# A change to a kernel

A Trainium2 kernel in Tile. Each change is traced through the code before it is run; then its result is given, and at the end why.

## The inputs

From the reference program:

~~~python
D_MODEL = 1024
BATCH = 1
SEQ = 256
DEPTH = 2
HEAD_DIM = 64
N_HEADS_A = 8
N_KV_A = 2
HPG_A = N_HEADS_A // N_KV_A
N_HEADS_B = 8
N_HEADS = N_HEADS_A + N_HEADS_B
WIDTH_A = N_HEADS_A * HEAD_DIM
WIDTH_B = N_HEADS_B * HEAD_DIM
MIX_WIDTH = WIDTH_A + WIDTH_B
KV_A = N_KV_A * HEAD_DIM
IN_SPLITS = (WIDTH_A, KV_A, KV_A, KV_A, KV_A, KV_A, KV_A, N_HEADS_A * 3, WIDTH_B, WIDTH_B, WIDTH_B)
IN_WIDTH = sum(IN_SPLITS)
CMP_LEN = 32
CMP_STRIDE = 16
CMP_HIDDEN = 256
SEL_BLOCK = 64
SEL_TOPK = 16
WIN_A = 512
NSA_QBLOCK = 64
DIL_PAIRS = ((128, 1), (512, 4), (2048, 16))
N_BUCKETS = 32
MAX_DISTANCE = 2048
D_FF = 2816
N_EXPERTS = 8
TOP_K = 2
D_FF_EXPERT = 3584
MOE_CHUNK = 256
RMS_EPS = 1e-6
NEG = -1e30
SCALE = HEAD_DIM ** -0.5
kernel_name = 'hymba_nsa_dilated_moe_trunk'
_drawn_inputs = setup_inputs
def setup_inputs(seed: int = 0) -> dict:
    key = jax.random.key(seed)
    k = jax.random.split(key, 24)
    n_dense = (DEPTH + 1) // 2
    n_moe = DEPTH // 2
    def nrm(kk, shape, scale):
        return jax.random.normal(kk, shape, jnp.float32) * scale
    def gain(kk, shape):
        return 1.0 + 0.02 * jax.random.normal(kk, shape, jnp.float32)
    return {
        'x': nrm(k[0], (BATCH, SEQ, D_MODEL), 1.0),
        'rel_bias': nrm(k[1], (N_BUCKETS, N_HEADS), 0.5),
        'attn_norm': gain(k[2], (DEPTH, D_MODEL)),
        'w_in': nrm(k[3], (DEPTH, D_MODEL, IN_WIDTH), D_MODEL ** -0.5),
        'nsa_q_norm': gain(k[4], (DEPTH, HEAD_DIM)),
        'nsa_k_norm': gain(k[5], (DEPTH, 3, HEAD_DIM)),
        'cmp_pos': nrm(k[6], (DEPTH, 2, CMP_LEN, HEAD_DIM), 0.1),
        'cmp_w1': nrm(k[7], (DEPTH, 2, CMP_LEN * HEAD_DIM, CMP_HIDDEN), (CMP_LEN * HEAD_DIM) ** -0.5),
        'cmp_b1': nrm(k[8], (DEPTH, 2, CMP_HIDDEN), 0.01),
        'cmp_w2': nrm(k[9], (DEPTH, 2, CMP_HIDDEN, HEAD_DIM), CMP_HIDDEN ** -0.5),
        'dil_q_norm': gain(k[10], (DEPTH, HEAD_DIM)),
        'dil_k_norm': gain(k[11], (DEPTH, HEAD_DIM)),
        'out_norm': gain(k[12], (DEPTH, MIX_WIDTH)),
        'w_out': nrm(k[13], (DEPTH, MIX_WIDTH, D_MODEL), MIX_WIDTH ** -0.5),
        'ffn_norm': gain(k[14], (DEPTH, D_MODEL)),
        'ffn_w_gate': nrm(k[15], (n_dense, D_MODEL, D_FF), D_MODEL ** -0.5),
        'ffn_w_up': nrm(k[16], (n_dense, D_MODEL, D_FF), D_MODEL ** -0.5),
        'ffn_w_down': nrm(k[17], (n_dense, D_FF, D_MODEL), D_FF ** -0.5),
        'router_w': nrm(k[18], (n_moe, D_MODEL, N_EXPERTS), D_MODEL ** -0.5),
        'exp_w_gate': nrm(k[19], (n_moe, N_EXPERTS, D_MODEL, D_FF_EXPERT), D_MODEL ** -0.5),
        'exp_w_up': nrm(k[20], (n_moe, N_EXPERTS, D_MODEL, D_FF_EXPERT), D_MODEL ** -0.5),
        'exp_w_down': nrm(k[21], (n_moe, N_EXPERTS, D_FF_EXPERT, D_MODEL), D_FF_EXPERT ** -0.5),
    }
def setup_inputs(seed=0):
    import zlib
    import numpy as np
    out = dict(_drawn_inputs(seed))
    spreads = {}
    factors = {'nsa_k_norm': 3.559, 'cmp_b1': 3.361, 'dil_q_norm': 2.712, 'dil_k_norm': 3.335}
    for name, (base, spread) in spreads.items():
        noise = np.random.default_rng([zlib.crc32(name.encode()), seed]).standard_normal(out[name].shape)
        drawn = base * np.exp(spread * noise) if base else spread * noise
        out[name] = jnp.asarray(drawn.astype(out[name].dtype))
    for name, factor in factors.items():
        out[name] = (out[name] * factor).astype(out[name].dtype)
    return out
~~~

## The kernel

This version passes the check below. Parts that the changes do not touch are left out, as marked.

~~~python
import math
from contextlib import ExitStack
import numpy as np
import concourse.bass as bass
import concourse.tile as tile
from concourse import mybir
from concourse._compat import with_exitstack
F32 = mybir.dt.float32
F32R = mybir.dt.float32r
BF16 = mybir.dt.bfloat16
I32 = mybir.dt.int32
U32 = mybir.dt.uint32
# ... lines 13 to 17 left out
S = 256
NT = 2
D = 1024
KD = 8
L = 2
HD = 64
DFF = 2816
KFF = DFF // 128
NE = 8
FE = 3584
EPS = 1e-6
BIG = 1e30
NCMP = 15
W_A = 1304
GELU_C = math.sqrt(2.0 / math.pi)
C_ID, C_TRI, C_IOTA, C_BDM, C_VALID, C_END = 0, 128, 256, 386, 394, 396
R_AN, R_FN, R_ON, R_POS, R_B1, R_END = 0, 16, 32, 48, 112, 120
W1_AFTER = 0
MM, TR, ACC = 3, 2, 2
COMPRESS_FIRST = False
# ... lines 38 to 44 stand in the diff
        self.nc, self.specs, self.plain = nc, specs, plain
        self.raw_pool, self.part_pool = raw_pool, part_pool
        self.n_raw, self.n_part = n_raw, n_part
        self.raw = {}
        self.spare = {}
        self.ready = []
        self.loaded = self.used = 0
    def load(self, upto):
        while self.loaded < min(upto, len(self.specs)):
            src, nk, w = self.specs[self.loaded]
            if self.loaded in self.spare:
                t = self.raw_pool.tile([128, 2048], F32, name="raw", tag=self.spare[self.loaded])
            else:
                t = self.raw_pool.tile([128, 2048], F32, name="raw", tag="raw", bufs=self.n_raw)
            self.nc.sync.dma_start(out=t[:, :nk * w].rearrange("p (k w) -> p k w", w=w), in_=src)
            self.raw[self.loaded] = t
            self.loaded += 1
    def take_raw(self, i):
        self.load(i + 1)
        _, nk, w = self.specs[i]
        return self.raw.pop(i)[:, :nk * w].rearrange("p (k w) -> p k w", w=w)
    def next_raw(self):
# ... lines 67 to 69 left out
        _, nk, w = self.specs[self.used]
        self.used += 1
        return raw, nk, w
# ... lines 73 to 75 left out
    def take(self):
        raw, nk, w = self.next_raw()
        out = []
        step = max(1, 1024 // w // 2 * 2)
        for k in range(0, nk, step):
            m = min(step, nk - k)
            src = raw[:, k:k + m, :].rearrange("p k w -> p (k w)")
            hi = self.part_pool.tile([128, 1024], F32R, name="whi", tag="whi", bufs=self.n_part)
            lo = self.part_pool.tile([128, 1024], F32R, name="wlo", tag="wlo", bufs=self.n_part)
            self.parts(src, hi[:, :m * w], lo[:, :m * w])
            out += [(hi[:, i * w:(i + 1) * w], lo[:, i * w:(i + 1) * w]) for i in range(m)]
        return out
class Flow:
# ... lines 89 to 93 left out
    def hi(self):
        ws = self.ws
        if ws.used < len(ws.specs):
            raw, nk, w = ws.next_raw()
            src = raw.rearrange("p k w -> p (k w)")
            hi = self.pool.tile([128, 2048], F32R, name="whi", tag="ehi", bufs=N_HI)
            ws.nc.scalar.activation(hi, src, AF.Copy)
            self.his.append((src, hi, nk, w))
    def lo(self):
        if self.his:
            src, hi, nk, w = self.his.pop(0)
            lo = self.pool.tile([128, 2048], F32R, name="wlo", tag="elo", bufs=N_LO)
            self.ws.nc.vector.tensor_tensor(out=lo, in0=src, in1=hi.bitcast(F32), op=ALU.subtract)
            self.full.append([(hi[:, i * w:(i + 1) * w], lo[:, i * w:(i + 1) * w]) for i in range(nk)])
            self.freed += 1
            self.ws.load(self.freed + self.deep)
    def take(self):
        return self.full.pop(0)
@with_exitstack
def trunk_kernel(ctx: ExitStack, tc: tile.TileContext, T: dict, out: bass.AP):
# ... lines 114 to 116 left out
    main = ctx.enter_context(tc.tile_pool(name="main", bufs=1))
    ps = ctx.enter_context(tc.tile_pool(name="ps", bufs=2, space=PSUM))
    dram = ctx.enter_context(tc.tile_pool(name="dram", bufs=1, space=DRAM))
    def bank(tag, bufs, name):
        return ps.tile([128, 512], F32, name=name, tag=tag, bufs=bufs)
    def mm_bank(name):
        return bank("mm", MM, name)
    def tr_bank(name):
        return bank("tr", TR, name)
    def cmp_bank(name):
        return bank("cmp", 1, name)
    def acc_bank(name):
        return bank("acc", ACC, name)
    BANKS_A = (tr_bank,)
    BANKS_B = (tr_bank, cmp_bank)
    specs, plain, w1_at = [], set(), []
    def cols(w, k0, nk, c0, cw):
        specs.append((w[k0 * 128:(k0 + nk) * 128, c0:c0 + cw].rearrange("(k p) f -> p k f", p=128), nk, cw))
    def rows(w, r0, nk):
        specs.append((w[r0 * 128:(r0 + nk) * 128, :].rearrange("(k p) f -> p k f", p=128), nk, D))
# ... lines 137 to 143 stand in the diff
            cols(w, 0, 4, c0, cw)
            cols(w, 4, 4, c0, cw)
        for i, (c0, cw) in enumerate(B_CHUNKS):
            cols(w, 0, 4, W_A + c0, cw)
            cols(w, 4, 4, W_A + c0, cw)
            if i == W1_AFTER:
                w1_at.append(len(specs))
                for q in range(2):
                    for v in range(2):
                        cols(T["cmp_w1"][l, v], q * 8, 8, 0, 256)
                        plain.add(len(specs) - 1)
        w = T["w_out"][l]
        for k0 in (0, 4):
            for c0 in (0, 512):
                cols(w, k0, 4, c0, 512)
        if l % 2 == 0:
            for c0, cw in FFN_CHUNKS:
                for w in (T["ffn_w_gate"][l // 2], T["ffn_w_up"][l // 2]):
                    cols(w, 0, 4, c0, cw)
                    cols(w, 4, 4, c0, cw)
            for c0 in (0, 512):
                for k0 in range(0, KFF, 4):
                    cols(T["ffn_w_down"][l // 2], k0, min(4, KFF - k0), c0, 512)
        else:
            seq = [(e, c) for e in range(NE) for c in range(len(MOE_CHUNKS))]
            first = len(specs)
# ... lines 170 to 185 stand in the diff
    sp.dma_start(out=vec0, in_=T["attn_norm"].rearrange("l (k p) -> (l k) p", p=128))
    cc = const.tile([128, C_END], F32, name="cc")
    sp.dma_start(out=cc, in_=T["c_pack"])
    for c in range(2):
        for t in range(NT):
            f = slice(c * 512, (c + 1) * 512)
            sp.dma_start(out=h[t][:, f], in_=T["x"][0, t * 128:(t + 1) * 128, f])
        ws.load(c + 1)
    ws.load(4)
    ident = cc[:, C_ID:C_ID + 128]
    tri = cc[:, C_TRI:C_TRI + 128]
    iota = cc[:, C_IOTA:C_IOTA + NE]
    slot = cc[:, C_IOTA + 1:C_IOTA + 129]
    bdm = cc[:, C_BDM:C_BDM + 8]
    valid = cc[:, C_VALID:C_VALID + 1]
    def columns(vec, name):
        n = vec.shape[0]
        b = tr_bank(name)
        pe.transpose(b[:, :n], vec, ident[:n, :n])
# ... lines 205 to 211 left out
    def gain(row, l, k):
        return column(row + l * KD + k)
    def late_constants():
        vec1 = const.tile([R_END - R_FN, 128], F32, name="vec1")
        for row, end, v in ((R_FN, R_ON, T["ffn_norm"].rearrange("l (k p) -> (l k) p", p=128)),
                            (R_ON, R_POS, T["out_norm"].rearrange("l (k p) -> (l k) p", p=128)),
                            (R_POS, R_B1, T["cmp_pos"].rearrange("l v (q r) d -> (l v q) (r d)", r=2)),
                            (R_B1, R_END, T["cmp_b1"].rearrange("l v (u p) -> (l v u) p", p=128))):
# ... lines 220 to 222 left out
        for r in range(2):
            pool.dma_start(out=vec2[0:2, r], in_=T["nsa_q_norm"])
            pool.dma_start(out=vec2[2:8, r], in_=T["nsa_k_norm"].rearrange("l b d -> (l b) d"))
            pool.dma_start(out=vec2[8:10, r], in_=T["dil_q_norm"])
            pool.dma_start(out=vec2[10:12, r], in_=T["dil_k_norm"])
        relb = const.tile([32, 16], F32, name="relb")
        pool.dma_start(out=relb, in_=T["rel_bias"])
        w2 = const.tile([128, L * 2, 2, HD], F32, name="w2")
        pool.dma_start(out=w2, in_=T["cmp_w2"].rearrange("l v (u p) d -> p (l v) u d", p=128))
        wr = const.tile([128, KD, NE], F32, name="wr")
        pool.dma_start(out=wr, in_=T["router_w"][0].rearrange("(k p) e -> p k e", p=128))
        tv2 = tr_bank("tv2")
        pe.transpose(tv2[:, :12], vec2.rearrange("p r d -> p (r d)"), ident[:12, :12])
# ... lines 236 to 238 left out
        dve.tensor_scalar(out=qg, in0=hg, scalar1=-(HD ** -0.5), scalar2=None, op0=ALU.mult)
# ... lines 240 to 242 left out
    before = const.tile([128, 128], BF16, name="before")
    dve.tensor_copy(before, tri)
    scr = dram.tile([16, 512], F32, name="scr")
    def bias_rows(apool):
        oh = apool.tile([32, 512], F32, name="oh", tag="ns", bufs=2)
        pool.dma_start(out=oh, in_=T["c_onehot"])
        cn = apool.tile([16, 512], F32, name="cn", tag="ns", bufs=2)
        pool.dma_start(out=cn, in_=T["c_neg"])
# ... lines 251 to 253 left out
        dve.scalar_tensor_tensor(out=rv, in0=b[0:16, :], scalar=-1.0, in1=cn, op0=ALU.mult, op1=ALU.add)
        sp.dma_start(out=scr, in_=rv)
    def rsqrt(ms, shape, name):
        y = main.tile(shape, F32, name=f"y_{name}", tag="rs_y_" + name, bufs=2)
        w = main.tile(shape, F32, name=f"w_{name}", tag="rs_w_" + name)
        ish = main.tile(shape, I32, name=f"i_{name}", tag="rs_i_" + name)
        dve.tensor_single_scalar(out=ish, in_=ms.bitcast(I32), scalar=1, op=ALU.logical_shift_right)
        dve.tensor_scalar(out=y.bitcast(I32), in0=ish, scalar1=-1.0, scalar2=float(0x5f3759df),
                          op0=ALU.mult, op1=ALU.add)
        for _ in range(3):
            dve.tensor_tensor(out=w, in0=y, in1=y, op=ALU.mult)
            dve.scalar_tensor_tensor(out=w, in0=w, scalar=-0.5, in1=ms, op0=ALU.mult, op1=ALU.mult)
            dve.scalar_tensor_tensor(out=y, in0=w, scalar=1.5, in1=y, op0=ALU.add, op1=ALU.mult)
        return y
    def mean_eps(ss, shape, n, name):
        ms = main.tile(shape, F32, name=f"ms_{name}", tag="rs_m_" + name, bufs=2)
        dve.tensor_scalar(out=ms, in0=ss, scalar1=1.0 / n, scalar2=EPS, op0=ALU.mult, op1=ALU.add)
        return ms
    def row_rstd(src, n, name):
        ss = main.tile([128, NT], F32, name="ss", tag="ss_" + name, bufs=2)
        for t in range(NT):
            junk = main.tile([128, D], BF16, name="junk", tag="junk")
            act.activation(junk[:, :n], src[t], AF.Square, accum_out=ss[:, t:t + 1])
        return rsqrt(mean_eps(ss, [128, NT], n, name), [128, NT], name)
    def split_psum(hi, lo, src, scale=None):
        if scale is None:
            act.activation(hi, src, AF.Copy)
            dve.tensor_tensor(out=lo, in0=src, in1=hi.bitcast(F32), op=ALU.subtract)
        else:
            act.activation(hi, src, AF.Copy, scale=scale)
            dve.scalar_tensor_tensor(out=lo, in0=src, scalar=scale, in1=hi.bitcast(F32),
                                     op0=ALU.mult, op1=ALU.subtract)
    def transpose_split(src, row, l, hi, lo, ks):
        for i in range(0, len(ks), 2):
            b = tr_bank("ut").rearrange("p (k t) -> p k t", k=2)
            for j in range(2):
                c = (i + j) * 128
                for t in range(NT):
                    pe.transpose(b[:, j, t * 128:(t + 1) * 128], src[t][:, c:c + 128], ident)
            for j in range(2):
                split_psum(hi[:, i + j, :], lo[:, i + j, :], b[:, j, :], gain(row, l, ks[i + j]))
    def lift(row, l, c0, cw, hi, lo):
        ks = range(c0 // 128, (c0 + cw) // 128)
        k = slice(ks[0], ks[-1] + 1)
        transpose_split([h[t][:, c0:c0 + cw] for t in range(NT)], row, l, hi[:, k, :], lo[:, k, :], ks)
    def turn_h(c0, cw, ht):
        for k in range(c0 // 128, (c0 + cw) // 128, 2):
            b = tr_bank("ut")
            for j in range(2):
                for t in range(NT):
                    pe.transpose(b[:, j * S + t * 128:j * S + (t + 1) * 128], h[t][:, (k + j) * 128:(k + j + 1) * 128],
                                 ident)
            dst = ht[:, k:k + 2, :].rearrange("p k t -> p (k t)")
# ... lines 307 to 310 left out
    def residual(c0, cw, y, scale=None):
        for t in range(NT):
            f = h[t][:, c0:c0 + cw]
            if scale is None:
                dve.tensor_tensor(out=f, in0=y[t], in1=f, op=ALU.add)
            else:
                dve.scalar_tensor_tensor(out=f, in0=y[t], scalar=scale[:, t:t + 1], in1=f, op0=ALU.mult, op1=ALU.add)
    def parts():
        hi = main.tile([128, KD, S], F32R, name="uhi", tag="uhi")
        lo = main.tile([128, KD, S], F32R, name="ulo", tag="ulo")
# ... lines 321 to 323 left out
    def out_banks(bank, cw):
        if cw == 512:
            return [bank("y") for _ in range(NT)]
        b = bank("y")
        return [b[:, t * cw:(t + 1) * cw] for t in range(NT)]
    def product3(dst, xh, xl, wh, wl, first, last):
        pe.matmul(dst, xh, wh, start=first, stop=False)
        pe.matmul(dst, xl, wh, start=False, stop=False)
        pe.matmul(dst, xh, wl, start=False, stop=last)
    def dense(dst, hi, lo, cw):
        for half in range(2):
            for k, (wh, wl) in enumerate(ws.take(), half * 4):
                for t in range(NT):
                    c = slice(t * 128, (t + 1) * 128)
                    product3(dst[t][:, :cw], hi[:, k, c], lo[:, k, c], wh, wl, k == 0, k == KD - 1)
    def attention(l, apool, hi, lo, following):
        ta = [main.tile([128, 4, 384], F32, name=f"ta{g}", tag=f"x{g}") for g in range(2)]
        tb = main.tile([128, 8, 256], F32, name="tb", tag="x3")
# ... lines 342 to 351 left out
        def back_to_front(tbl, hd, x0, n, step=1):
            last = tbl.shape[-1] - 1 - x0
            return tbl[:, hd, last:(last - n * step if last >= n * step else None):-step]
        rs = row_rstd(h, D, "h")
        qv = main.tile([128, 2, NT, 512], F32, name="qv", tag="x7")
        qa, vb = qv[:, 0], qv[:, 1]
        pa = main.tile([128, NT, W_A - 512], F32, name="pa", tag="x6")
        pb = main.tile([128, NT, 1024], F32, name="pb", tag="x5")
        def project(c0, cw, off=0):
            dst = [mm_bank("pj") for _ in range(NT)]
            dense(dst, hi, lo, cw)
            return dst
        def evacuate(dst, pj, c0, cw):
            for t in range(NT):
                act.activation(pj[:, t, c0:c0 + cw], dst[t][:, :cw], AF.Copy, scale=rs[:, t:t + 1])
        def head_rstd(src, n, name, scale=None):
            ss = apool.tile([128, NT, n], F32, name="hss", tag="hss_" + name)
            for t in range(NT):
                sq = apool.tile([128, 512], F32, name="sq", tag="sq", bufs=SQ)
                for i, v in enumerate(src[t]):
                    w = v.shape[-1]
                    act.activation(sq[:, i * w:(i + 1) * w], v, AF.Square,
                                   scale=1.0 if scale is None else scale[:, t:t + 1])
                dve.tensor_reduce(out=ss[:, t, :], in_=sq[:, :n * HD].rearrange("p (n d) -> p n d", d=HD),
                                  axis=AX.X, op=ALU.add)
            r = rsqrt(mean_eps(ss, [128, NT, n], HD, name), [128, NT, n], name)
            if scale is not None:
                dve.tensor_tensor(out=r, in0=r, in1=scale.unsqueeze(2).to_broadcast([128, NT, n]), op=ALU.mult)
            return r
        def norm_heads(dst, pj, c0, name, paired=False):
            r = head_rstd([[dst[t]] for t in range(NT)], 8, name, rs)
            for t in range(NT):
                o = pj[:, t, c0:c0 + 512]
                if paired:
                    dve.tensor_tensor(out=o.rearrange("p (i g d) -> p g i d", g=2, d=HD),
                                      in0=dst[t].rearrange("p (g i d) -> p g i d", g=2, d=HD),
                                      in1=r[:, t, :].rearrange("p (g i) -> p g i", g=2).unsqueeze(3)
                                      .to_broadcast([128, 2, 4, HD]), op=ALU.mult)
                else:
                    dve.tensor_tensor(out=o.rearrange("p (i d) -> p i d", d=HD),
                                      in0=dst[t].rearrange("p (i d) -> p i d", d=HD),
                                      in1=r[:, t, :].unsqueeze(2).to_broadcast([128, 8, HD]), op=ALU.mult)
        def norm_keys():
            k = [[pa[:, t, 256:384], pa[:, t, 512:640]] for t in range(NT)]
            r = head_rstd(k, 4, "ka")
            for t in range(NT):
                for i in range(2):
                    v = k[t][i].rearrange("p (n d) -> p n d", d=HD)
                    dve.tensor_tensor(out=v, in0=v, in1=r[:, t, 2 * i:2 * i + 2].unsqueeze(2)
                                      .to_broadcast([128, 2, HD]), op=ALU.mult)
        def heads_t(dst, pj, c0, n, scale):
            for i in range(0, n, 2):
                m = min(2, n - i)
                b = tr_bank("ht")
                for j in range(m):
                    for t in range(NT):
                        c = c0 + (i + j) * 128
                        pe.transpose(b[:, j * S + t * 128:j * S + (t + 1) * 128], pj[:, t, c:c + 128], ident)
                if isinstance(dst, tuple):
                    hi, lo = [d[:, i:i + m, :].rearrange("p i t -> p (i t)") for d in dst]
                    split_psum(hi, lo, b[:, :m * S], scale)
                else:
                    act.activation(dst[:, i:i + m, :].rearrange("p i t -> p (i t)"), b[:, :m * S], AF.Copy, scale=scale)
        def branch(units, t, scores, vpj, tbl, banks):
# ... lines 416 to 418 left out
            def front(u, k):
# ... lines 420 to 423 left out
                for i, (hd, _, _, den) in enumerate(u):
                    c = slice(i * J, (i + 1) * J)
                    dve.tensor_tensor_reduce(ns[:, c], b[:, c], back_to_front(tbl[hd // 4], hd % 4, x0, J), 1.0, 3.0e38,
                                             ALU.add, ALU.min, mn[:, i:i + 1])
# ... lines 428 to 445 left out
            for k, u in enumerate(units):
                _, ns = front(u, k)
# ... lines 448 to 600 left out
        def group_b(ob):
            qkt = main.tile([128, 8, S], F32, name="qktb", tag="x4")
# ... lines 603 to 605 left out
            for t in range(NT):
# ... lines 607 to 610 left out
                def scores(b, u):
                    for i, (hd, _, _, _) in enumerate(u):
# ... lines 613 to 621 left out
                dve.tensor_tensor(out=ob[:, t, :].rearrange("p (i d) -> p i d", d=HD),
                                  in0=o.rearrange("p (i d) -> p i d", d=HD),
                                  in1=rd.unsqueeze(2).to_broadcast([128, 8, HD]), op=ALU.mult)
        def w_out(oh, ol, scale, banks, after=None):
            for c in range(2):
                w = ws.take()
                for g0, cw in column_groups(c, after is not None):
                    y = out_banks(banks[c], cw)
                    g = slice(g0, g0 + cw)
                    for t in range(NT):
                        s = slice(t * 128, (t + 1) * 128)
                        for k, (wh, wl) in enumerate(w):
                            product3(y[t], oh[:, k, s], ol[:, k, s], wh[:, g], wl[:, g], k == 0, k == 3)
                    residual(c * 512 + g0, cw, y, scale)
# ... lines 636 to 644 left out
        po = main.tile([128, 8, S], F32R, name="po", tag="uhi")
# ... lines 646 to 649 left out
        pob = main.tile([128, 8, S], F32R, name="pob", tag="x4")
        transpose_split([ob[:, t, :] for t in range(NT)], R_ON, l, pob[:, 0:4], pob[:, 4:8], range(4, 8))
        w_out(po[:, 0:4], po[:, 4:8], ra, (mm_bank, mm_bank))
        rb = row_rstd([ob[:, t, :] for t in range(NT)], 512, "ob")
        nxt, after = following()
        w_out(pob[:, 0:4], pob[:, 4:8], rb, (mm_bank, acc_bank), after)
        return nxt
    def ffn(l, hi, lo):
        rs = row_rstd(h, D, "h")
        th, tl = [[main.tile([128, 8, S], F32R, name=name, tag=f"x{x0 + i}") for i in range(3)]
                  for name, x0 in (("th", 1), ("tl", 4))]
        def turn(c0, cw, hc):
            for f in range(0, cw // 128, 2):
                b = tr_bank("fT")
                for j in range(2):
                    for t in range(NT):
                        pe.transpose(b[:, j * S + t * 128:j * S + (t + 1) * 128],
                                     hc[:, t, (f + j) * 128:(f + j + 1) * 128], ident)
                i, k = divmod(c0 // 128 + f, 8)
                split_psum(th[i][:, k:k + 2, :].rearrange("p k t -> p (k t)"),
                           tl[i][:, k:k + 2, :].rearrange("p k t -> p (k t)"), b)
        for i, (c0, cw) in enumerate(FFN_CHUNKS):
            gh = main.tile([128, 2, NT, 512], F32, name="gh", tag=("x0", "x7")[i % 2])
            sg, hc = gh[:, 0], gh[:, 1]
            gb = [mm_bank("fg") for _ in range(NT)]
            dense(gb, hi, lo, cw)
            for t in range(NT):
                act.activation(sg[:, t, :cw], gb[t][:, :cw], AF.Silu, scale=rs[:, t:t + 1])
            ub = [acc_bank("fu") for _ in range(NT)]
            dense(ub, hi, lo, cw)
            for t in range(NT):
                dve.scalar_tensor_tensor(out=hc[:, t, :cw], in0=ub[t][:, :cw], scalar=rs[:, t:t + 1],
                                         in1=sg[:, t, :cw], op0=ALU.mult, op1=ALU.mult)
            turn(c0, cw, hc)
        hi, lo = parts()
        for c, bank in enumerate((mm_bank, acc_bank)):
            y = [bank("y") for _ in range(NT)]
            for k in range(KFF):
                if k % 4 == 0:
                    w = ws.take()
# ... lines 690 to 695 left out
    def moe(l, mpool, ht, hg):
        wg = mpool.tile([128, KD, NE], F32, name="wg")
        dve.tensor_tensor(out=wg, in0=wr, in1=column(R_FN + l * KD, KD).unsqueeze(2).to_broadcast([128, KD, NE]), op=ALU.mult)
        lb = [mm_bank("lg")[:, 0:NE] for _ in range(NT)]
        for k in range(KD):
            for t in range(NT):
                pe.matmul(lb[t], ht[:, k, t * 128:(t + 1) * 128], wg[:, k, :], start=(k == 0), stop=(k == KD - 1))
        mx = mpool.tile([128, NT, 8], F32, name="mx")
        ix = mpool.tile([128, NT, 8], U32, name="ix")
# ... lines 705 to 707 left out
        fx = mpool.tile([128, NT, 8], F32, name="fx")
        dve.tensor_copy(fx, ix)
        ie = iota.unsqueeze(1).to_broadcast([128, NT, NE])
        def per_expert(v):
            return v.unsqueeze(2).to_broadcast([128, NT, NE])
        one = [mpool.tile([128, NT, NE], F32, name=f"one{i}") for i in range(2)]
        sel = mpool.tile([128, NT, NE], BF16, name="sel")
        for i in range(2):
            dve.tensor_tensor(out=one[i], in0=ie, in1=per_expert(fx[:, :, i]), op=ALU.is_equal)
        dve.tensor_tensor(out=sel, in0=one[0], in1=one[1], op=ALU.add)
        rb = tr_bank("rk")
        pe.matmul(rb[:, 0:NE], before, sel[:, 0, :], start=True, stop=True)
        pe.matmul(rb[:, NE:2 * NE], ones, sel[:, 0, :], start=True, stop=False)
        pe.matmul(rb[:, NE:2 * NE], before, sel[:, 1, :], start=False, stop=True)
        pos = mpool.tile([128, NT, NE], F32, name="pos")
        dve.scalar_tensor_tensor(out=pos, in0=rb[:, 0:2 * NE].rearrange("p (t e) -> p t e", t=NT), scalar=1.0, in1=sel,
                                 op0=ALU.add, op1=ALU.mult)
        cb = tr_bank("count")
        for t in range(NT):
            pe.matmul(cb[:, 0:NE], ones, sel[:, t, :], start=(t == 0), stop=(t == NT - 1))
        few = mpool.tile([128, NE], F32, name="few")
        dve.tensor_scalar(out=few, in0=cb[:, 0:NE], scalar1=64.0, scalar2=None, op0=ALU.is_le)
        number = mpool.tile([128, NE], I32, name="number")
        dve.tensor_copy(number, cb[:, 0:NE])
        most = mpool.tile([128, 1], F32, name="most")
        dve.tensor_reduce(out=most, in_=cb[:, 0:NE], axis=AX.X, op=ALU.max)
# ... lines 734 to 736 left out
        both = mpool.tile([128, 128], F32, name="both")
        for i in range(2):
            dve.tensor_tensor(out=both[:, i * 64:(i + 1) * 64], in0=ident[:, 0:64], in1=ident[:, 64:128], op=ALU.add)
        rs = row_rstd(h, D, "h")
        def slots(e):
            so = mpool.tile([128, NT, 128], F32, name="so", tag="so", bufs=2)
            own = so[:, 0, :]
            dve.scalar_tensor_tensor(out=own, in0=again, scalar=few[:, e:e + 1], in1=slot, op0=ALU.mult, op1=ALU.add)
# ... lines 745 to 747 left out
            x = main.tile([128, KD, 2, 128], F32R, name="xe", tag=("ulo", "uhi")[e % 2])
            held[e] = [so, x]
        def gather(e, k):
            so, x = held[e][:2]
            b = tr_bank("ga")
            for j in range(4):
                f = slice((k + j) * 128, (k + j + 1) * 128)
                for t in range(NT):
                    pe.matmul(b[:, j * 128:(j + 1) * 128], hg[:, t, f], so[:, t, :], start=(t == 0), stop=(t == NT - 1))
            return x[:, k:k + 4], b
        def upper(x, b):
            act.activation(x[:, :, 0, :], b.rearrange("p (k t) -> p k t", k=4), AF.Copy)
        def lower(x, b):
            dve.tensor_tensor(out=x[:, :, 1, :], in0=b.rearrange("p (k t) -> p k t", k=4),
                              in1=x[:, :, 0, :].bitcast(F32), op=ALU.subtract)
        def rstd_of(e):
            so = held[e][0]
            b = tr_bank("rl")
            for t in range(NT):
                pe.matmul(b[:, 0:1], so[:, t, :], rs[:, t:t + 1], start=(t == 0), stop=(t == NT - 1))
            rl = mpool.tile([128, 1], F32, name="rl", tag="rl", bufs=2)
            dve.tensor_copy(rl, b[:, 0:1])
            held[e] += rl, pe.value_load(number[0:1, e:e + 1], min_val=0, max_val=S)
        held = {}
        slots(0)
        for k in (0, 4):
            x = gather(0, k)
            upper(*x)
            lower(*x)
        rstd_of(0)
        gt = mpool.tile([128, 2, NT], F32, name="gt")
        dve.tensor_tensor(out=gt[:, 1, :], in0=mx[:, :, 1], in1=mx[:, :, 0], op=ALU.subtract)
        dve.tensor_tensor(out=gt[:, 1, :], in0=gt[:, 1, :], in1=rs, op=ALU.mult)
        act.activation(gt[:, 1, :], gt[:, 1, :], AF.Exp)
        dve.tensor_scalar(out=gt[:, 0, :], in0=gt[:, 1, :], scalar1=1.0, scalar2=None, op0=ALU.add)
        dve.reciprocal(out=gt[:, 0, :], in_=gt[:, 0, :])
        dve.tensor_tensor(out=gt[:, 1, :], in0=gt[:, 1, :], in1=gt[:, 0, :], op=ALU.mult)
        gte = mpool.tile([128, NT, NE], F32, name="gte")
        for i in range(2):
            dve.tensor_tensor(out=one[i], in0=one[i], in1=per_expert(gt[:, i, :]), op=ALU.mult)
        dve.tensor_tensor(out=gte, in0=one[0], in1=one[1], op=ALU.add)
        def place(e):
            so = held[e][0]
            b = tr_bank("pl")
            for t in range(NT):
                pe.transpose(b[:, t * 128:(t + 1) * 128], so[:, t, :], ident)
            for t in range(NT):
                pe.matmul(b[:, 256:257], so[:, t, :], gte[:, t, e:e + 1], start=(t == 0), stop=(t == NT - 1))
            st = mpool.tile([128, S], F32R, name="st", tag="st", bufs=3)
            act.activation(st, b[:, 0:256], AF.Copy)
            gs = mpool.tile([128, 1], F32, name="gs", tag="gs", bufs=2)
            dve.tensor_copy(gs, b[:, 256:257])
            return st, gs
        flag = mpool.tile([128, 1], I32, name="flag")
        dve.tensor_scalar(out=flag, in0=most, scalar1=-128.0, scalar2=0.0, op0=ALU.add, op1=ALU.max)
        over = nc.values_load(flag[0:1, 0:1], min_val=0, max_val=128)
        acc = [mpool.tile([128, D], F32, name=f"acc{t}") for t in range(NT)]
# ... lines 805 to 807 left out
            with cond.Else():
                few()
        HI, LO, MIX = slice(0, 128), slice(128, 256), slice(64, 192)
        def terms(e, x, mix, steps):
            x = x.rearrange("p k i t -> p k (i t)")
            def many():
                for b, k, wh, wl, first, last in steps:
                    product3(b, x[:, k, HI], x[:, k, LO], wh, wl, first, last)
            def few():
                for b, k, wh, wl, first, last in steps:
                    pe.matmul(b, x[:, k, MIX], wh, start=first, stop=False)
                    pe.matmul(b, x[:, k, MIX], wl, start=False, stop=last)
            if mix:
# ... lines 821 to 842 stand in the diff
                if lower:
                    dve.scalar_tensor_tensor(out=yhl[:, 1, f], in0=y[n], scalar=gs, in1=yhl[:, 0, f].bitcast(F32),
                                             op0=ALU.mult, op1=ALU.subtract)
                else:
                    act.activation(yhl[:, 0, f], y[n], AF.Copy, scale=gs)
        def scatter(c, t, first, pair):
            f = slice(c * 512, (c + 1) * 512)
            b = tr_bank("scat")
            for i, (st, yhl) in enumerate(pair):
                for j in range(2):
                    pe.matmul(b, st[:, t * 128:(t + 1) * 128], yhl[:, j, f], start=(i + j == 0), stop=(i + j == 2))
            return t, f, first, b
        def gain_of(t, f, first, b):
            dve.tensor_tensor(out=acc[t][:, f], in0=(h if first else acc)[t][:, f], in1=b, op=ALU.add)
        last = len(MOE_CHUNKS) - 1
        seq = [(e, c) for e in range(NE) for c in range(len(MOE_CHUNKS))]
        left, pair = [], []
        flow = Flow(ws, mpool, DEEP)
        with tc.manual_schedule():
            prev = None
            for _ in range(N_HI):
# ... lines 864 to 914 stand in the diff
                        weigh(gs, y, yhl, False)
                        weigh(gs, y, yhl, True)
                        pair[-1] = st, yhl
                        if pe_ % 2:
# ... lines 919 to 935 stand in the diff
        def store():
            for n in range(2):
                for t in range(NT):
                    f = slice(n * 512, (n + 1) * 512)
                    sp.dma_start(out=out[0, t * 128:(t + 1) * 128, f], in_=acc[t][:, f])
        store()
        with tc.If(over > 0):
            beyond(l, mpool, acc, pos, gte, rs)
            store()
    def beyond(l, mpool, acc, pos, gte, rs):
        pg = mpool.tile([128, 2, NT, NE], F32, name="pg")
        dve.tensor_scalar(out=pg[:, 0], in0=pos, scalar1=-128.0, scalar2=None, op0=ALU.add)
        dve.tensor_copy(pg[:, 1], gte)
        keep = dram.tile([128, 2 * NT, NE], F32, name="keep")
        sp.dma_start(out=keep, in_=pg.rearrange("p a t e -> p (a t) e"))
        def piece(src, nk, w):
            t = main.tile([128, 2048], F32, name="raw", tag="raw", bufs=N_RAW).rearrange("p (k w) -> p k w", w=w)
            sp.dma_start(out=t, in_=src.rearrange("e (k p) f -> p (e k) f", p=128))
            return t
        with tc.For_i(0, NE, 1) as e:
            es = bass.ds(e, 1)
            c = mpool.tile([128, 2 * NT, 1], F32, name="bc", tag="bc")
            sp.dma_start(out=c, in_=keep[:, :, es])
            so = mpool.tile([128, NT, 128], F32, name="bso", tag="so", bufs=2)
            for t in range(NT):
                dve.tensor_scalar(out=so[:, t, :], in0=slot, scalar1=c[:, t, :], scalar2=None, op0=ALU.is_equal)
            b = tr_bank("bq")
            for i in range(2):
                for t in range(NT):
                    pe.matmul(b[:, i:i + 1], so[:, t, :], c[:, NT + t, :] if i == 0 else rs[:, t:t + 1],
                              start=(t == 0), stop=(t == NT - 1))
            gs = mpool.tile([128, 2], F32, name="bgs", tag="rl", bufs=2)
            dve.tensor_copy(gs, b[:, 0:2])
            x = main.tile([128, KD, 128], F32, name="bx", tag="uhi")
            for k in range(KD):
                b = tr_bank("bg")
                f = slice(k * 128, (k + 1) * 128)
                for t in range(NT):
# ... lines 974 to 980 stand in the diff
                    b = mm_bank("bgu")
                    for half in range(2):
                        wt = piece(T[w][l // 2, es, half * 512:(half + 1) * 512, f], 4, 512)
                        for kk in range(4):
                            k = half * 4 + kk
                            pe.matmul(b, x[:, k, :], wt[:, kk, :], start=(k == 0), stop=(k == KD - 1))
                    gu.append(b)
                sg = mpool.tile([128, 512], F32, name="bsg", tag="esg")
                act.activation(sg, gu[0], AF.Silu, scale=gs[:, 1:2])
                hc = sg
                dve.scalar_tensor_tensor(out=hc, in0=gu[1], scalar=gs[:, 1:2], in1=sg, op0=ALU.mult, op1=ALU.mult)
# ... lines 992 to 998 stand in the diff
                    wt = piece(T["exp_w_down"][l // 2, es, r0:r0 + 256, :], 2, D)
                    for kk in range(2):
# ... lines 1001 to 1007 stand in the diff
            st = mpool.tile([128, S], F32, name="bst", tag="st", bufs=3)
            act.activation(st, b[:, 0:256], AF.Copy)
            for m in range(2):
                f = slice(m * 512, (m + 1) * 512)
                ys = mpool.tile([128, 512], F32, name="bys", tag="esg")
                act.activation(ys, y[m], AF.Copy, scale=gs[:, 0:1])
                for t in range(NT):
                    b = tr_bank("bs")
                    pe.matmul(b, st[:, t * 128:(t + 1) * 128], ys, start=True, stop=True)
                    dve.tensor_tensor(out=acc[t][:, f], in0=acc[t][:, f], in1=b, op=ALU.add)
    hi, lo = parts()
    for c in range(2):
        lift(R_AN, 0, c * 512, 512, hi, lo)
    hg, qg, relb, w2, wr = late_constants()
    for l in range(L):
        def to_ffn():
            hi, lo = parts()
            return (hi, lo), lambda c0, cw: lift(R_FN, l, c0, cw, hi, lo)
        def to_moe():
            ht = main.tile([128, KD, S], F32, name="ht", tag="uhi")
            row = main.tile([128, D], F32, name="row", tag="x1")
            v = T["ffn_norm"][l]
            sp.dma_start(out=row, in_=bass.AP(tensor=v.tensor, offset=v.offset, ap=[[0, 128], [1, D]]))
            hg = main.tile([128, NT, D], F32, name="hg_rows", tag="x0")
            def after(c0, cw):
                turn_h(c0, cw, ht)
                f = slice(c0, c0 + cw)
                for t in range(NT):
                    dve.tensor_tensor(out=hg[:, t, f], in0=h[t][:, f], in1=row[:, f], op=ALU.mult)
            return (ht, hg), after
        with tc.tile_pool(name=f"attn{l}", bufs=1) as apool:
# ... lines 1039 to 1043 left out
        else:
            parts_scope.close()
            with tc.tile_pool(name=f"moe{l}", bufs=1) as mpool:
                moe(l, mpool, *nxt)
# ... lines 1048 to 1066 left out
_INS = ['x', 'rel_bias', 'attn_norm', 'w_in', 'nsa_q_norm', 'nsa_k_norm', 'cmp_pos', 'cmp_w1', 'cmp_b1', 'cmp_w2',
        'dil_q_norm', 'dil_k_norm', 'out_norm', 'w_out', 'ffn_norm', 'ffn_w_gate', 'ffn_w_up', 'ffn_w_down',
        'router_w', 'exp_w_gate', 'exp_w_up', 'exp_w_down']
_OUTS = [((1, S, D), 'float32')]
def kernel(**inputs):
# ... lines 1072 to 1085 left out
    for i, (shape, dtype) in enumerate(_OUTS):
# ... lines 1087 to 1093 left out
~~~

## The check

Each version is built for the chip and then run in the instruction-level simulator with its race detector on. The run must end, and the outputs must be finite and agree with the reference within bounds. A version can fail by a data race, a semaphore race, a deadlock, NaN or inf, wrong values, a read of memory that it has not written, or a refusal by the build. The simulator fills memory that was never written with NaN and refuses most reads of bytes that still belong to an earlier tile. Tile gives a tile its slot at its first write; tiles of one tag take their slots in the order in which the code first writes them, while other ready work may be reordered; a deadlock over slots is found when the kernel is built.

## Change 1, to the kernel above

~~~diff
--- before.py
+++ after.py
@@ -38,7 +38,7 @@
 SQ = 2
 PER = 1
 N_RAW, N_PART = 4, 5
-DEEP = N_RAW + 5
+DEEP = N_RAW + 4
 N_HI, N_LO = 4, 3
 class Weights:
     def __init__(self, nc, specs, plain, raw_pool, part_pool, n_raw, n_part):
@@ -137,7 +137,7 @@
     A_CHUNKS = [(512, 512), (1024, 280), (0, 512)]
     B_CHUNKS = [(512, 512), (0, 512), (1024, 512)]
     FFN_CHUNKS = [(c, min(512, DFF - c)) for c in range(0, DFF, 512)]
-    MOE_CHUNKS = [(c, 512) for c in range(0, FE, 512)]
+    MOE_CHUNKS = [(c, min(1024, FE - c)) for c in range(0, FE, 1024)]
     for l in range(L):
         w = T["w_in"][l]
         for c0, cw in A_CHUNKS:
@@ -170,16 +170,18 @@
             for i in range(len(seq) + 1):
                 if i < len(seq):
                     e, c = seq[i]
+                    c0, cw = MOE_CHUNKS[c]
                     for w in (T["exp_w_gate"][l // 2, e], T["exp_w_up"][l // 2, e]):
-                        cols(w, 0, 4, c * 512, 512)
-                        cols(w, 4, 4, c * 512, 512)
+                        for k0 in range(0, KD, 2048 // cw):
+                            cols(w, k0, 2048 // cw, c0, cw)
                 if i > 0:
                     pe_, pc = seq[i - 1]
-                    for r0 in (0, 2):
-                        rows(T["exp_w_down"][l // 2, pe_], pc * 4 + r0, 2)
+                    c0, cw = MOE_CHUNKS[pc]
+                    for r0 in range(c0 // 128, (c0 + cw) // 128, 2):
+                        rows(T["exp_w_down"][l // 2, pe_], r0, 2)
     parts_scope = ExitStack()
     ws = Weights(nc, specs, plain, main, parts_scope.enter_context(tc.tile_pool(name="parts", bufs=1)), N_RAW, N_PART)
-    later = ("x6", "x5", "x3", "x7", "x4")
+    later = ("x6", "x5", "x3", "x7")
     ws.spare = {i: later[(i - first) % DEEP - N_RAW] for i in range(first, len(specs)) if (i - first) % DEEP >= N_RAW}
     h = [main.tile([128, D], F32, name=f"h{t}") for t in range(NT)]
     vec0 = const.tile([R_FN, 128], F32, name="vec0")
@@ -821,22 +823,24 @@
                 by_number(e, many, few)
             else:
                 many()
-        def up(e, x, b, half, mix):
-            terms(e, x, mix, [(b, k, wh, wl, k == 0, k == KD - 1) for k, (wh, wl) in enumerate(flow.take(), half * 4)])
-        def down(e, c, ht, y, half):
-            terms(e, ht, True, [(y[n], half * 2 + i, wh[:, n * 512:(n + 1) * 512], wl[:, n * 512:(n + 1) * 512],
-                                 c + half + i == 0, c == len(MOE_CHUNKS) - 1 and half + i == 2)
-                                for i, (wh, wl) in enumerate(flow.take()) for n in range(2)])
-        def turn(e, hc):
+        def up(e, x, bs, k0, mix):
+            terms(e, x, mix, [(b, k, wh[:, n * 512:(n + 1) * 512], wl[:, n * 512:(n + 1) * 512], k == 0, k == KD - 1)
+                              for k, (wh, wl) in enumerate(flow.take(), k0) for n, b in enumerate(bs)])
+        def down(e, c, ht, y, k0):
+            nb = MOE_CHUNKS[c][1] // 128
+            terms(e, ht, True, [(y[n], k, wh[:, n * 512:(n + 1) * 512], wl[:, n * 512:(n + 1) * 512],
+                                 c + k == 0, c == len(MOE_CHUNKS) - 1 and k == nb - 1)
+                                for k, (wh, wl) in enumerate(flow.take(), k0) for n in range(2)])
+        def turn(e, hc, ht, i):
             b = tr_bank("eT")
             def many():
                 for f in range(4):
-                    pe.transpose(b[:, f * 128:(f + 1) * 128], hc[:, f * 128:(f + 1) * 128], ident)
+                    pe.transpose(b[:, f * 128:(f + 1) * 128], hc[:, i, f * 128:(f + 1) * 128], ident)
             def few():
                 for f in range(4):
-                    pe.matmul(b[:, f * 128:(f + 1) * 128], hc[:, f * 128:(f + 1) * 128], both, start=True, stop=True)
+                    pe.matmul(b[:, f * 128:(f + 1) * 128], hc[:, i, f * 128:(f + 1) * 128], both, start=True, stop=True)
             by_number(e, many, few)
-            return mpool.tile([128, 4, 2, 128], F32R, name="eth", tag="eth"), b
+            return ht[:, i * 4:(i + 1) * 4], b
         def weigh(gs, y, yhl, lower):
             for n in range(2):
                 f = slice(n * 512, (n + 1) * 512)
@@ -864,51 +868,64 @@
                 flow.hi()
             for _ in range(N_LO):
                 flow.lo()
+            def parts_on():
+                flow.hi()
+                flow.lo()
+            def turned(e, c, hc):
+                ht = main.tile([128, 8, 2, 128], F32R, name="eth", tag="x4")
+                work = [turn(e, hc, ht, i) for i in range(MOE_CHUNKS[c][1] // 512)]
+                for w in work:
+                    upper(*w)
+                if (e, c) != seq[0]:
+                    parts_on()
+                for w in work:
+                    lower(*w)
+                return ht
             for step in seq + [None]:
                 e, c = step or (NE, 0)
                 if step:
                     _, x, rl, _ = held[e]
-                    b = mm_bank("eg")
-                    up(e, x, b, 0, False)
-                    flow.hi()
-                    flow.lo()
-                    up(e, x, b, 1, False)
-                    sg = mpool.tile([128, 512], F32, name="esg", tag="esg")
-                    act.activation(sg, b, AF.Silu, scale=rl)
-                    add = scatter(*left.pop(0)) if left else None
-                    flow.hi()
-                    flow.lo()
-                    if add:
-                        gain_of(*add)
-                    b = mm_bank("eu")
-                    up(e, x, b, 0, True)
-                    flow.hi()
-                    flow.lo()
-                    up(e, x, b, 1, True)
-                    dve.scalar_tensor_tensor(out=sg, in0=b, scalar=rl, in1=sg, op0=ALU.mult, op1=ALU.mult)
-                    flow.hi()
-                    flow.lo()
+                    cw = MOE_CHUNKS[c][1]
+                    nb, nk = cw // 512, 2048 // cw
+                    g = [mm_bank("eg") for _ in range(nb)]
+                    sg = mpool.tile([128, 2, 512], F32, name="esg", tag="esg")
+                    add = None
+                    for k0 in range(0, KD, nk):
+                        up(e, x, g, k0, False)
+                        if k0 + nk == KD:
+                            for n in range(nb):
+                                act.activation(sg[:, n], g[n], AF.Silu, scale=rl)
+                        if k0 == nk and left:
+                            add = scatter(*left.pop(0))
+                        parts_on()
+                        if add:
+                            gain_of(*add)
+                            add = None
+                    u = [mm_bank("eu")] + [cmp_bank("eu") for _ in range(nb - 1)]
+                    for k0 in range(0, KD, nk):
+                        up(e, x, u, k0, True)
+                        if k0 + nk == KD:
+                            for n in range(nb):
+                                dve.scalar_tensor_tensor(out=sg[:, n], in0=u[n], scalar=rl, in1=sg[:, n],
+                                                         op0=ALU.mult, op1=ALU.mult)
+                        parts_on()
                 if prev:
                     pe_, pc, ht = prev
                     if pc == 0:
                         y = [acc_bank("ey") for _ in range(2)]
-                    down(pe_, pc, ht, y, 0)
-                    flow.hi()
-                    flow.lo()
-                    g = None
-                    if step and e + 1 < NE and c in (3, 4):
-                        g = gather(e + 1, (c - 3) * 4)
-                    down(pe_, pc, ht, y, 1)
+                    pnb = MOE_CHUNKS[pc][1] // 128
+                    for k0 in range(0, pnb, 2):
+                        down(pe_, pc, ht, y, k0)
+                        ga = None
+                        if k0 == 0 and step and e + 1 < NE and c in (2, 3):
+                            ga = gather(e + 1, (c - 2) * 4)
+                            upper(*ga)
+                        if k0 + 2 < pnb:
+                            parts_on()
+                        if ga:
+                            lower(*ga)
                     if step:
-                        ht, b = turn(e, sg)
-                        upper(ht, b)
-                    flow.hi()
-                    flow.lo()
-                    if step:
-                        lower(ht, b)
-                    if g:
-                        upper(*g)
-                        lower(*g)
+                        ht = turned(e, c, sg)
                     if pc == last:
                         st, gs = pair[-1]
                         yhl = main.tile([128, 2, D], F32R, name="yhl", tag=f"x{1 + pe_ % 2}")
@@ -919,17 +936,15 @@
                             left.extend((n, t, pe_ == 1, pair) for n in range(2) for t in range(NT))
                             pair = []
                 elif step:
-                    ht, b = turn(e, sg)
-                    upper(ht, b)
-                    lower(ht, b)
+                    ht = turned(e, c, sg)
                 if step:
                     prev = e, c, ht
                     if c == 1:
                         pair.append(place(e))
                     if e + 1 < NE:
-                        if c == 2:
+                        if c == 1:
                             slots(e + 1)
-                        if c == 5:
+                        if c == 3:
                             rstd_of(e + 1)
             while left:
                 gain_of(*scatter(*left.pop(0)))
@@ -974,7 +989,7 @@
                     pe.matmul(b[:, 0:128], h[t][:, f], so[:, t, :], start=(t == 0), stop=(t == NT - 1))
                 act.activation(x[:, k, :], b[:, 0:128], AF.Copy, scale=gain(R_FN, l, k))
             y = [acc_bank("by") for _ in range(2)]
-            for n in range(len(MOE_CHUNKS)):
+            for n in range(FE // 512):
                 f = slice(n * 512, (n + 1) * 512)
                 gu = []
                 for w in ("exp_w_gate", "exp_w_up"):
@@ -992,7 +1007,7 @@
                 b = tr_bank("bT")
                 for j in range(4):
                     pe.transpose(b[:, j * 128:(j + 1) * 128], hc[:, j * 128:(j + 1) * 128], ident)
-                ht = mpool.tile([128, 512], F32, name="bht", tag="eth")
+                ht = main.tile([128, 512], F32, name="bht", tag="x4")
                 act.activation(ht, b, AF.Copy)
                 for half in range(2):
                     r0 = n * 512 + half * 256
@@ -1001,7 +1016,7 @@
                         k = half * 2 + kk
                         for m in range(2):
                             pe.matmul(y[m], ht[:, k * 128:(k + 1) * 128], wt[:, kk, m * 512:(m + 1) * 512],
-                                      start=(n + k == 0), stop=(n == len(MOE_CHUNKS) - 1 and k == 3))
+                                      start=(n + k == 0), stop=(n == FE // 512 - 1 and k == 3))
             b = tr_bank("bp")
             for t in range(NT):
                 pe.transpose(b[:, t * 128:(t + 1) * 128], so[:, t, :], ident)
~~~

### Trace

1. Hunks in order.
   - `DEEP` goes from 9 to 8.
   - `MOE_CHUNKS` becomes (0,1024), (1024,1024), (2048,1024), (3072,512).
   - The MoE spec list is rebuilt from those widths, and `later` loses `x4`.
   - `up`, `down` and `turn` take a list of banks, a starting `k0` and a column group `i`.
   - The step loop is rewritten: `parts_on`, `turned`, `sg` as [128,2,512], `u` on one `mm` and one `cmp` bank, `eth` on main's `x4`. `gather` moves to c = 2, 3, `slots` to c = 1, `rstd_of` to c = 3.
   - `beyond` uses `FE // 512`, and `bht` moves to `x4`.

2. Does the order of weight specs match the order of takes?
   - Width 1024 gives `2048 // cw` = 2, so gate has k0 = 0,2,4,6 (4 specs), up has 4, and down has rows in pairs over 8 blocks (4 specs).
   - Width 512 gives 2, 2 and 2. One expert is 3·12 + 6 = 42 specs, 336 in all.
   - The loop takes `for k0 in range(0, KD, nk)` for gate, the same for up, then `range(0, pnb, 2)` for the previous chunk. Spec trip i also lists gate and up of step i, then down of step i−1.
   - At step (0,0) there is no down. At `None` only the two of (7,3) remain. The orders agree.
   - Each spec is 2·1024 or 4·512 = 2048 columns, the size of the raw, hi and lo tiles.

3. Can `flow.take()` pop an empty list, or can the rings get ahead?
   - Four `hi` and three `lo` run first. Each gate and up take is followed by `parts_on()`.
   - Each down take is followed by it `if k0 + 2 < pnb`, and the last by the call in `turned`, which skips it only for `seq[0]`, where no down ran. So three are always ready before a take.
   - The tail stops in `if ws.used < len(ws.specs)` and `if self.his`. At `None` the two last takes were made earlier.
   - hi number 4 reuses the slot of hi 0, emitted after take 0. lo number 3 does the same with three slots. Both reuses follow their last readers in program order.

4. Raw ring with `DEEP` 8.
   - Indices mod 8 of 0..3 go to `raw`; 4..7 go to `later[0..3]`, which is `x6, x5, x3, x7`. No index reaches a fifth entry.
   - `self.ws.load(self.freed + self.deep)` after lo 0 permits spec 8, which takes the raw slot of spec 0. Its hi and lo have both been emitted, so the wait can be met.
   - The body of `next_raw` is left out. `take_raw` loads only `i + 1`, and no printed line asks for more than `freed + deep`.

5. Is `x4` free for `eth`?
   - Its earlier holders are `qktb`, `pob` and the FFN's `tl`. `pob` is last read by `w_out` before `moe`.
   - The spare list no longer names the tag, and `yhl` uses x1 and x2, `hg` x0.
   - 8·2·128·4 = 8 KiB, as large as `qktb`. `esg` grows by 2 KiB while the 4 KiB `eth` leaves mpool, so space falls.
   - With one slot, the new `ht` is first written by `upper` after all downs of the previous `ht` were emitted, so the slot wait points backwards only.

6. PSUM slots.
   - Tags are mm 3, tr 2, acc 2, cmp 1: eight banks.
   - A wide step takes mm for g0, g1, u0 and cmp for u1. The next g0 reuses a bank whose `Silu` was emitted; the next u1 follows the `scalar_tensor_tensor` that read the last.
   - The narrow step takes two mm and no cmp.
   - tr: could `gather` plus two turns make three live? `lower(*ga)` is emitted before `turned`, so at most two are live there. `scatter` is closed by `gain_of` after one `parts_on`.
   - acc: `y` is renewed at `pc == 0`, one step after `weigh` read the old pair.

7. Indices and accumulation.
   - In `up` at k0 = 2 the entries are k = 2,3 and n = 0,1; `wh[:, n * 512:(n + 1) * 512]` fits width 1024. Start holds only at k = 0 and stop at 7, per bank.
   - The two banks are separate, so the Trainium skill's PSUM page, where a first matmul clears the bits of its whole bank, raises no clash.
   - `down`: `c + k == 0` is true only for chunk 0, k 0; stop comes at c = 3, k = 3 since nb = 4.
   - In the narrow chunk `ht[:, 4:8]` stays unwritten. Are those columns read? k reaches only 3, and `turned` handles only i = 0, so neither they nor `sg[:, 1]` are read.

8. The few-token branch. Gate still runs with mix false, so both row halves hold the gate. Up with `MIX` yields the upper and lower contributions, and `both` sums them in each 512 group. The `turn` indices `hc[:, i, f * 128...]` cover both groups.

9. Per-expert state with four steps instead of seven.
   - `slots(e+1)` at the end of c = 1 precedes `gather` at c = 2 (k 0..3) and c = 3 (k 4..7). Both see pnb = 8 and k0 = 0. `rstd_of` at the end of c = 3 extends `held` before step (e+1,0) unpacks four values.
   - `x` alternates ulo/uhi; x(e−1) was last read in (e−1,3).
   - `so` has two slots: so(e+1) replaces so(e−1), whose last use was `place(e-1)`.

10. Do the four scatters finish before `yhl` is reused?
   - Experts 0 and 1 fill `left` at step (2,0), after that step's gate. Pops come at (2,1), (2,2), (2,3) and (3,0).
   - The next write of `x1` is expert 2's `weigh`, in (3,0) after `turned`. The fourth pop is in that step's gate loop, at `k0 == nk`, hence earlier. There is no spare step, but the order holds.
   - `st` has three slots: `place(2)` takes the third at (2,1), and `place(3)` at (3,1) takes the first after the last pop.

11. Engine cycles under `manual_schedule`.
   - At (e,2): PE down then gather; ACT `upper(ga)` then hi; DVE lo then `lower(ga)`; PE further downs, then transposes that need `sg`, which DVE finished earlier.
   - In `turned`, ACT runs both uppers, then hi. That hi needs the slot freed by the last down, ahead of the turns on PE. No wait points forward.
   - `sg` has one slot: the next `Silu` follows the turns that read it.

12. Legality. `upper` and `Silu` are ACT reads of PSUM into SBUF. The stt takes one PSUM input, `u[n]`, and one SBUF tensor, `sg`, which meets the one-PSUM-input limit in the Trainium skill's PSUM page. In `beyond`, seven trips of 512 cover 3584, and `bht` [128,512] fits x4.

13. No fault remains. The riskiest access is the `yhl` overwrite at (3,0), closed by `if k0 == nk and left:` popping the fourth scatter earlier in that step. The next is the one-slot `eth` on `x4`, closed by `turned` following every `down`. The forecast is a pass; the residual risk is in the unprinted `next_raw` and `by_number` bodies.

Verdict before the run: it passes the check (chance of passing: 86 in 100).

### Result

The version passed the check. It also gave the right result on a Trainium2 chip.

## Why change 1 passed

A near version deadlocked:

~~~text
DeadlockException: Deadlock detected!
Tile pl_5444 (needed by I-5445, InstMatmult from kernel.py::795) is waiting for a slot of tag 'tr' of pool 'ps' (bufs=2); all of that tag's slots are held by eT_5414, eT_5424.
Tile wlo_5438 (needed by I-5439, InstTensorTensor from kernel.py::106) is waiting for a slot of tag 'elo' of pool 'moe1' (bufs=3); all of that tag's slots are held by wlo_5334, wlo_5361, wlo_5388.
Tile whi_5436 (needed by I-5437, InstActivation from kernel.py::100) is waiting for a slot of tag 'ehi' of pool 'moe1' (bufs=4); all of that tag's slots are held by whi_5303, whi_5332, whi_5359, whi_5386.
[cut]
~~~

From that version to this one:

~~~diff
--- before.py
+++ after.py
@@ -877,5 +877,6 @@
                 for w in work:
                     upper(*w)
-                parts_on()
+                if (e, c) != seq[0]:
+                    parts_on()
                 for w in work:
                     lower(*w)
~~~

The tightest place is `turned`, where DVE gets `parts_on()` before the `lower` calls that free both `tr` banks. The rings hold four hi and three lo pieces, so each `parts_on()` must be paid for by a finished take. In step (0,0) all eight gate and up takes have already been followed by one, and no down has run; `if (e, c) != seq[0]:` skips the unpaid call.

The near version makes it. The flow is then one piece ahead: 13 hi after 8 takes. That first excess can clear, since PE goes straight on to the gate take of (0,1). At the end of (0,1), after take 20, hi number 25 and lo number 24 need the slots of piece 21, which only the gate take of (0,2) frees. On PE, `place(0)` comes before that take and needs a `tr` bank. Both are held by eT_5414 and eT_5424, whose `lower` waits behind wlo_5438 on DVE. The message names these three waits (pl_5444, wlo_5438, whi_5436) and four whi and three wlo holders; the closing link, the gate take behind `place`, follows from the code's order.

In the passing version, hi number 24 needs only piece 20, taken by the last down, ahead of the turns.

The trace in hindsight. The forecast was right. Step 3 decided it: the skip applies to `seq[0]`, "where no down ran"; step 11 adds that the slot comes from the last down, "ahead of the turns on PE". Step 6 never set `place` against the two eT banks.

Step 3, "three are always ready before a take": at the tail only two pieces remain before take 335 and one before 336. Step 3, "the two last takes were made earlier": both takes run at `None`; their splits were made earlier. Step 3, "the last by the call in `turned`": at `None` no `turned` runs after the last down, which does no harm, since every piece is split by then.

Step 8 rests on left-out lines (`again`, `by_number`), step 4 partly on `next_raw`. The pass settles these for this input in the simulator, and the correct chip result for that run. The trace named no fault.

To carry over. When a manually scheduled loop refills fixed rings, count refills against takes at the first step too, and follow any refill placed before an operation that frees a PSUM bank to the next use of that bank on the taking engine.
